# A change to a kernel

A Trainium2 kernel in Tile for eight cores. Each change is traced through the code before it is run; then its result is given, and at the end why.

## The inputs

From the reference program:

~~~python
D_MODEL = 1024
BATCH = 1
SEQ = 1024
DEPTH = 1
HEAD_DIM = 64
A_HEADS = 8
A_KV = 2
A_REP = A_HEADS // A_KV
A_WINDOW = 128
A_BLOCK = 128
B_HEADS = 8
B_KV = 2
B_REP = B_HEADS // B_KV
CMP_LEN = 32
CMP_STRIDE = 16
CMP_HIDDEN = 256
SEL_BLOCK = 64
SEL_TOPN = 16
SEL_Q_CHUNK = 64
B_WINDOW = 512
B_WIN_BLOCK = 128
N_BUCKETS = 32
MAX_EXACT = 16
MAX_DIST = 128
TOTAL_HEADS = A_HEADS + B_HEADS
N_GROUPS = 4
EXPERTS_PER_GROUP = 8
N_EXPERTS = N_GROUPS * EXPERTS_PER_GROUP
TOP_K_IN_GROUP = 2
EXPERT_FF = 512
MOE_BLOCK = 128
RMS_EPS = 1e-5
NEG = -1e30
FORCE = 1e9
A_QW = A_HEADS * HEAD_DIM
A_KVW = A_KV * HEAD_DIM
B_QW = B_HEADS * HEAD_DIM
B_KVW = B_KV * HEAD_DIM
IN_SIZES = (A_QW, A_KVW, A_KVW, B_QW, B_KVW, B_KVW, B_KVW, B_KVW, B_KVW, B_KVW, 3 * B_HEADS, 2 * D_MODEL)
IN_COLS = sum(IN_SIZES)
kernel_name = "hybrid_swa_sink_nsa_hier_moe"
_drawn_inputs = setup_float32
def setup_float32(seed: int = 0) -> dict:
    key = jax.random.key(0)
    keys = iter(jax.random.split(key, 24))
    nrm = lambda shape, scale: jax.random.normal(next(keys), shape, jnp.float32) * scale
    L = DEPTH
    return {
        "x": nrm((BATCH, SEQ, D_MODEL), 1.0),
        "rel_bias": nrm((N_BUCKETS, TOTAL_HEADS), 0.5),
        "norm_mix": 1.0 + nrm((L, D_MODEL), 0.1),
        "w_in": nrm((L, D_MODEL, IN_COLS), D_MODEL ** -0.5),
        "a_sinks": nrm((L, A_HEADS), 0.5),
        "cmp_pos_k": nrm((L, CMP_LEN, HEAD_DIM), 0.5),
        "cmp_w1_k": nrm((L, CMP_LEN * HEAD_DIM, CMP_HIDDEN), (CMP_LEN * HEAD_DIM) ** -0.5),
        "cmp_w2_k": nrm((L, CMP_HIDDEN, HEAD_DIM), CMP_HIDDEN ** -0.5),
        "cmp_pos_v": nrm((L, CMP_LEN, HEAD_DIM), 0.5),
        "cmp_w1_v": nrm((L, CMP_LEN * HEAD_DIM, CMP_HIDDEN), (CMP_LEN * HEAD_DIM) ** -0.5),
        "cmp_w2_v": nrm((L, CMP_HIDDEN, HEAD_DIM), CMP_HIDDEN ** -0.5),
        "w_br_a": nrm((L, A_QW, D_MODEL), A_QW ** -0.5),
        "w_br_b": nrm((L, B_QW, D_MODEL), B_QW ** -0.5),
        "w_out": nrm((L, D_MODEL, D_MODEL), D_MODEL ** -0.5),
        "norm_ffn": 1.0 + nrm((L, D_MODEL), 0.1),
        "w_group": nrm((L, D_MODEL, N_GROUPS), D_MODEL ** -0.5),
        "b_group": nrm((L, N_GROUPS), 0.01),
        "w_expert": nrm((L, D_MODEL, N_EXPERTS), D_MODEL ** -0.5),
        "b_expert": nrm((L, N_EXPERTS), 0.01),
        "w1": nrm((L, N_EXPERTS, D_MODEL, EXPERT_FF), D_MODEL ** -0.5),
        "w3": nrm((L, N_EXPERTS, D_MODEL, EXPERT_FF), D_MODEL ** -0.5),
        "w2": nrm((L, N_EXPERTS, EXPERT_FF, D_MODEL), EXPERT_FF ** -0.5),
        "norm_final": 1.0 + nrm((D_MODEL,), 0.1),
    }
def setup_float32(seed=0):
    import zlib
    import numpy as np
    out = dict(_drawn_inputs(seed))
    spreads = {}
    factors = {'a_sinks': 6.97, 'b_group': 3.968, 'b_expert': 4.384}
    for name, (base, spread) in spreads.items():
        noise = np.random.default_rng([zlib.crc32(name.encode()), seed]).standard_normal(out[name].shape)
        drawn = base * np.exp(spread * noise) if base else spread * noise
        out[name] = __import__('jax').numpy.asarray(drawn.astype(out[name].dtype))
    for name, factor in factors.items():
        out[name] = (out[name] * factor).astype(out[name].dtype)
    return out
def setup_inputs():
    return {k: jnp.asarray(v).astype(jnp.bfloat16) for k, v in setup_float32(0).items()}
~~~

## The kernel

This version passes the check below. Parts that the changes do not touch are left out, as marked.

~~~python
import math
import ml_dtypes
import numpy as np
import concourse.bass as bass
from concourse import mybir
from concourse.libnrt import PhysicalAddress, get_dma_mask_from_physical, logical_to_physical_core_id
BF = mybir.dt.bfloat16
F32 = mybir.dt.float32
I32 = mybir.dt.int32
U32 = mybir.dt.uint32
ALU = mybir.AluOpType
ACTF = mybir.ActivationFunctionType
AX = mybir.AxisListType
GROUPS = [list(range(8))]
NEG = -1e30
EPS = 1e-5
S = 1024
D = 1024
P = 128
DBG = False
CAP = 96
# ... lines 22 to 36 left out
def _constants():
    c = {}
    c["ident"] = _bf(np.eye(128))
    c["flip"] = _bf(np.eye(128)[::-1])
    c["identf"] = np.eye(128, dtype=np.float32)
    n = np.arange(384) - 127
    oh = np.zeros((33, 2, 384), np.float32)
    for which, lim in ((0, 128), (1, 10**6)):
        ok = (n >= 0) & (n < lim)
        oh[_bucket(n)[ok], which, np.arange(384)[ok]] = 1.0
        oh[32, which, ~ok] = NEG
    full = np.concatenate([oh, oh[:, :, ::-1]], axis=1)
# ... lines 49 to 61 left out
    c["iotab"] = _bf(np.tile(np.arange(128), (128, 1)))
# ... lines 63 to 69 left out
def kernel(tc, ins, outs):
    nc = tc.nc
    V, A, G, T, Y = nc.vector, nc.scalar, nc.gpsimd, nc.tensor, nc.sync
# ... lines 73 to 85 left out
    with ExitStack() as top:
        wp = top.enter_context(tc.sbuf_pool(name="weights", bufs=1))
        hold = top.enter_context(tc.sbuf_pool(name="hold", bufs=1))
        es1 = top.enter_context(ExitStack())
        cp = es1.enter_context(tc.sbuf_pool(name="consts", bufs=1))
        hp = es1.enter_context(tc.sbuf_pool(name="post", bufs=1))
# ... lines 92 to 95 left out
        psS = esp.enter_context(tc.psum_pool(name="psS", bufs=2))
        psT = esp.enter_context(tc.psum_pool(name="psT", bufs=2))
        psO = esp.enter_context(tc.psum_pool(name="psO", bufs=2))
        E = mybir.EngineType
        ordered = top.enter_context(ExitStack())
        ordered.enter_context(tc.manual_schedule(engines={E.PE, E.Activation, E.DVE, E.Pool, E.SP}))
# ... lines 102 to 104 left out
        zt = hold.tile([P, D], BF, name="zt")
        V.memset(zt[:], 0.0)
        xts = [xp.tile([P, D], BF, name="xt", bufs=8) for _ in range(8)]
        def load_x(i):
            Y.dma_start(out=xts[i][:], in_=x[0, i * P:(i + 1) * P, :])
        ident = hold.tile([P, P], BF, name="ident")
# ... lines 111 to 119 left out
        mhalf = hold.tile([P, 8], F32, name="mhalf")
        V.memset(mhalf[:], -0.5)
        mhalf2 = cp.tile([P, 1], F32, name="mhalf2")
        onesm = hold.tile([P, P], BF, name="onesm")
        V.memset(onesm[:], 1.0)
        wrb = hold.tile([P, 8, 40], BF, name="wrb")
        V.memset(wrb[:], 0.0)
        rb_b = hold.tile([P, 40], BF, name="rb_b")
        V.memset(rb_b[:], NEG)
# ... lines 129 to 131 left out
        Y.dma_start(out=ident[:], in_=cd["ident"][:, :])
        load_x(1)
        Y.dma_start(out=gnorm[:], in_=ins["norm_mix"][0, :].rearrange("(k p) -> k p", p=P))
        A.activation(out=mhalf2[:], in_=mhalf[:, 0:1], func=ACTF.Square)
        for c0, col in ((64, kcol), (0, kcol + 128)):
            A.dma_start(out=wKV[:, :, c0:c0 + 64], in_=w_in[0, :, bass.ds(col, 64)].rearrange("(k p) c -> p k c", p=P))
# ... lines 138 to 144 left out
        identf = hold.tile([P, P], F32, name="identf")
        Y.dma_start(out=identf[:], in_=cd["identf"][:, :])
# ... lines 147 to 171 left out
        xres = hp.tile([P, D], BF, name="xres")
        gffn = hold.tile([P, D], BF, name="gffn")
        gfin = hold.tile([P, D], BF, name="gfin")
        iota = hold.tile([P, P], F32, name="iota")
        iotab = hold.tile([P, P], BF, name="iotab")
        tri = hold.tile([P, P], BF, name="tri")
        tok = hold.tile([P, 8, 4, 5], BF, name="tok")
        slotc = hold.tile([P, 2], F32, name="slotc")
        def late_loads():
# ... lines 181 to 183 left out
            Y.dma_start(out=iotab[:], in_=cd["iotab"][:, :])
# ... lines 185 to 187 left out
            with nc.allow_non_contiguous_dma("router weights"):
                Y.dma_start(out=wrb[:, :, 0:4], in_=ins["w_group"][0].rearrange("(k p) g -> p k g", p=P))
                Y.dma_start(out=wrb[:, :, 8:40], in_=ins["w_expert"][0].rearrange("(k p) g -> p k g", p=P))
            Y.dma_start(out=rb_b[:, 0:4], in_=ins["b_group"][0, :].partition_broadcast(P))
            Y.dma_start(out=rb_b[:, 8:40], in_=ins["b_expert"][0, :].partition_broadcast(P))
# ... lines 193 to 195 left out
        part0 = nc.dram_tensor("moe_part0", [S + P, 512], BF)
        part1 = nc.dram_tensor("moe_part1", [S + P, 512], BF)
        hn_all = nc.dram_tensor("hn_all", [S, D], BF)
        w1s, w3s, w2s = {}, {}, {}
        nbank = [0]
        def bank(shape, dt):
            nbank[0] += 1
            if nbank[0] % 2:
                return psT.tile(shape, dt, name="st", tag="st")
            return psO.tile(shape, dt, name="ot", tag="ot")
        pw = psS.tile([P, 1024], F32, name="sp")
        def warm(n):
            for _ in range(n):
                T.matmul(pw[:, 0:512], lhsT=zt[:, 0:P], rhs=zt[:, 0:512], start=True, stop=True)
# ... lines 210 to 214 left out
        rps = psS.tile([P, 1024], F32, name="sp")
        onesf = cp.tile([P, P], F32, name="onesf")
        V.memset(onesf[:], 1.0)
        junk2 = hold.tile([P, D], BF, name="junk2")
        junk3 = gffn
        def square(i):
            A.activation(out=junk2[:], in_=xts[i][:], func=ACTF.Square, scale=1.0 / 32.0, accum_out=ss[:, i:i + 1])
        def square_v(i):
            V.scalar_tensor_tensor(out=junk3[:], in0=xts[i][:], scalar=1.0 / 1024.0, in1=xts[i][:], op0=ALU.mult, op1=ALU.mult, accum_out=ss[:, i:i + 1])
        def root(i, n):
            V.tensor_scalar(out=rstd[:, i:i + n], in0=ss[:, i:i + n], scalar1=EPS, scalar2=None, op0=ALU.add)
            G.tensor_tensor(out=rstd[:, i:i + n], in0=rstd[:, i:i + n], in1=mhalf[:, 0:n], op=ALU.pow)
        def spread(i, eng):
            dg = dgs[:, i, :]
            eng.tensor_scalar(out=dg, in0=identf[:], scalar1=rstd[:, i:i + 1], scalar2=None, op0=ALU.mult)
            T.matmul(rps[:, i * P:(i + 1) * P], lhsT=onesf[:], rhs=dg, start=True, stop=True)
        tps = {}
        def turn(i):
            tps[i] = bank([P, 8, P], BF)
            for k in range(8):
                T.transpose(out=tps[i][:, k, :], in_=xts[i][:, k * P:(k + 1) * P], identity=ident[:])
        def keep(i, eng):
            (A.copy if eng is A else V.tensor_copy)(out=xT[:, :, i * P:(i + 1) * P], in_=tps[i][:])
# ... lines 238 to 259 left out
        def gain(w, c0, c1):
            G.tensor_tensor(out=w[:, :, c0:c1], in0=w[:, :, c0:c1], in1=(g8col if w is wQ else gcolf)[:].unsqueeze(2).to_broadcast([P, 8, c1 - c0]), op=ALU.mult)
        def project(h, w, pp=None, ks=range(8)):
            pp = bank([P, 512], F32) if pp is None else pp
            for k in ks:
                T.matmul(pp[:], lhsT=w[:, k, :], rhs=xT[:, k, h * 512:(h + 1) * 512], start=(k == 0), stop=(k == 7))
            return pp
        def keep_rows(dst, pp, lo, n, h):
            V.tensor_tensor(out=dst, in0=pp[lo:lo + n, :], in1=rrow[lo:lo + n, h * 512:(h + 1) * 512], op=ALU.mult)
        def project_t(h, w, m):
            pv = bank([P, 512], F32)
# ... lines 271 to 274 left out
        def keep_t(dst, pv, h, m):
            V.tensor_tensor(out=dst, in0=pv, in1=rstd[:, 4 * h:4 * h + 4].unsqueeze(2).to_broadcast([P, 4, m]), op=ALU.mult)
        for t, val in ((kS, 1.0), (kW, 1.0), (qB, 0.0)):
            G.memset(t[64:96, :], val)
# ... lines 279 to 284 left out
        gp = bank([P, 8], BF)
        T.transpose(out=gp[:], in_=gnorm[:], identity=ident[0:8, 0:8])
        V.tensor_copy(out=gcolf[:], in_=gp[:])
        keep(1, V)
        V.tensor_scalar(out=g8col[:], in0=gcolf[:], scalar1=0.125, scalar2=None, op0=ALU.mult)
# ... lines 290 to 302 left out
        for hh in range(2):
            T.matmul(pw[0:2, hh * 512:hh * 512 + 384], lhsT=relh[:], rhs=distoh[:, hh * 384:(hh + 1) * 384], start=True, stop=True)
        for hh in range(2):
            A.copy(out=br[:, hh, :], in_=pw[0:2, hh * 512:hh * 512 + 384])
# ... lines 307 to 326 left out
        A.copy(out=rrow[:, 0:512], in_=rps[:, 0:512])
        A.copy(out=rrow[:, 512:1024], in_=rps[:, 512:1024])
# ... lines 329 to 332 left out
        for hh in range(2):
            Y.dma_start(out=scr[hh:hh + 1, :], in_=br[hh:hh + 1, hh, :])
        for hh in range(2):
            for dl in range(2):
                src = scr[hh, :]
                Y.dma_start(out=btile[:, hh, (1 - dl) * 128:(2 - dl) * 128],
# ... lines 339 to 342 left out
        def release(dst, src):
            G.tensor_copy(out=dst, in_=src)
# ... lines 345 to 357 left out
        V.tensor_scalar(out=hrstd[:], in0=rstd[:], scalar1=0.5, scalar2=None, op0=ALU.mult)
        V.tensor_copy(out=ccol[:], in_=ccol_b[:])
        V.tensor_copy(out=sinkc[:], in_=sink_b[:])
        V.tensor_scalar(out=nsink[:], in0=sinkc[:], scalar1=-1.0, scalar2=None, op0=ALU.mult)
        V.tensor_scalar(out=qB[64:65, :], in0=kS[64:65, :], scalar1=ccol[64:65, :], scalar2=None, op0=ALU.mult)
        A.activation(out=gate[:], in_=gate[:], func=ACTF.Tanh, scale=0.5)
        V.tensor_scalar(out=gate[:], in0=gate[:], scalar1=1.0, scalar2=0.5, op0=ALU.add, op1=ALU.mult)
        pt = bank([P, 512], BF)
        T.transpose(out=pt[:, 0:32], in_=posn[:], identity=ident[0:32, 0:32])
        for n, t in enumerate((kck, kcv)):
            V.tensor_copy(out=t[0:64, 1024:1056], in_=pt[64 * n:64 * n + 64, 0:32])
            V.tensor_copy(out=t[64:128, 1024:1055], in_=pt[64 * n:64 * n + 64, 1:32])
        mgs = hp.tile([P, 8, 256], BF, name="mgs")
        tg = hp.tile([P, 2048], BF, name="tg")
        def merge_gate(c):
            pg = bank([P, 512], F32)
# ... lines 374 to 376 left out
            for ii in range(2):
                A.activation(out=mgs[:, 2 * c + ii, :], in_=pg[:, ii * 256:(ii + 1) * 256], func=ACTF.Tanh, scale=hrstd[:, 2 * c + ii:2 * c + ii + 1])
        merge_gate(0)
        merge_gate(1)
        esx.close()
        pTp = es1.enter_context(tc.sbuf_pool(name="pT", bufs=1))
        for e in range(3):
            w1s[e] = wp.tile([P, 8, 512], BF, name=f"w1_{e}")
            w3s[e] = wp.tile([P, 8, 512], BF, name=f"w3_{e}")
        def load_w(e, which, src):
            t = (w1s, w2s, w3s)[which - 1][e]
            release(t[0:1, 0, 0:1], src)
            Y.dma_start(out=t[:, :, :], in_=ins[f"w{which}"][0, e].rearrange("(k p) f -> p k f", p=P))
        late_loads()
        for pt_ in (part0, part1):
# ... lines 392 to 395 left out
        def turn_values(kd, v):
            pt = psT.tile([P, 8, 64], BF, name="st", tag="st")
            for i in range(8):
                T.transpose(out=pt[:, i, :], in_=recv[0:64, slot(kd), i * P:(i + 1) * P], identity=ident[0:64, 0:64])
            V.tensor_copy(out=v[:], in_=pt[:])
        csl = slot(1)
        V.tensor_copy(out=kA[0:64, :], in_=recv[64:128, slot(0), :])
        A.copy(out=kck[0:64, 0:1024], in_=recv[64:128, csl, :])
        V.tensor_copy(out=kck[64:128, 0:1023], in_=recv[64:128, csl, 1:1024])
        V.tensor_copy(out=kcv[0:64, 0:1024], in_=recv[0:64, csl, :])
        V.tensor_copy(out=kcv[64:128, 0:1023], in_=recv[0:64, csl, 1:1024])
        G.tensor_copy(out=kS[0:64, :], in_=recv[64:128, slot(2), :])
        G.tensor_copy(out=kW[0:64, :], in_=recv[64:128, slot(3), :])
        w2p = wp.tile([P, 2, 4, D], BF, name="w2p", tag="late")
        w2s[0], w2s[1] = w2p[:, 0], w2p[:, 1]
        osend = hp.tile([P, 8, P], BF, name="osend")
        orecv = hp.tile([P, 2, 8, 64], BF, name="orecv")
# ... lines 413 to 417 left out
        def near(sp, c, n, i, q, k, hh):
            b0 = i + 1 - n // P
            T.matmul(sp[:, c:c + n], lhsT=flip[:], rhs=btile[:, hh, 256 - n:256], start=True, stop=False)
            T.matmul(sp[:, c:c + n], lhsT=q[0:64, i * P:(i + 1) * P], rhs=k[0:64, b0 * P:b0 * P + n], start=False, stop=True)
        oA = psO.tile([P, 8, 64], F32, name="ot", tag="ot")
        def a_scores(g):
            sp = psS.tile([P, 1024], F32, name="sp")
            for ii in range(4):
                i = 4 * g + ii
                if i:
                    near(sp, ii * 256, 256, i, qA, kA, 0)
                else:
                    near(sp, 0, 128, 0, qA, kA, 0)
                    near(sp, 128, 128, 0, qA, kA, 0)
            ng = negA[:, 4 * g:4 * g + 4]
            V.tensor_reduce(out=ng, in_=sp[:].rearrange("p (i n) -> p i n", n=256), axis=AX.X, op=ALU.max, negate=True)
            V.tensor_scalar(out=ng, in0=ng, scalar1=nsink[:], scalar2=None, op0=ALU.min)
            pr = pTp.tile([P, 1024], BF, name="prc", bufs=2)
            for ii in range(4):
                i = 4 * g + ii
                c0 = ii * 256 + (0 if i else 128)
                A.activation(out=pr[:, c0:ii * 256 + 256], in_=sp[:, c0:ii * 256 + 256], func=ACTF.Exp, bias=negA[:, i:i + 1], accum_out=denA[:, i:i + 1])
            return pr
        def a_values(g, pr):
            pt = psT.tile([P, 8, P], BF, name="st", tag="st")
            lo = 0 if g else 1
            for b in range(lo, 8):
                T.transpose(out=pt[:, b, :], in_=pr[:, b * P:(b + 1) * P], identity=ident[:])
            pT = pTp.tile([P, 8, P], BF, name="pT", bufs=3)
            V.tensor_copy(out=pT[:, lo:8], in_=pt[:, lo:8])
# ... lines 448 to 452 left out
        def a_end():
            A.activation(out=es_a[:], in_=negA[:], func=ACTF.Exp, bias=sinkc[:])
            V.tensor_tensor(out=denA[:], in0=denA[:], in1=es_a[:], op=ALU.add)
            V.reciprocal(out=denA[:], in_=denA[:])
            V.tensor_tensor(out=osend[:, :, 0:64], in0=oA[:], in1=denA[:].unsqueeze(2).to_broadcast([P, 8, 64]), op=ALU.mult)
# ... lines 458 to 461 left out
        def compress(kv):
            t = kcv if kv else kck
            ph = phs[kv] = psT.tile([P, 2, 65], F32, name="st", tag="st")
# ... lines 465 to 470 left out
            V.tensor_tensor(out=xh[:, c, :], in0=ph[:, :, 0:63], in1=bcol[:, c].unsqueeze(2).to_broadcast([P, 2, 63]), op=ALU.add)
        def gelu2():
            V.tensor_tensor(out=x2[:], in0=xh[:], in1=xh[:], op=ALU.mult)
            V.tensor_scalar(out=x2[:], in0=x2[:], scalar1=0.044715, scalar2=1.0, op0=ALU.mult, op1=ALU.add)
            V.tensor_tensor(out=x2[:], in0=x2[:], in1=xh[:], op=ALU.mult)
            A.activation(out=x2[:], in_=x2[:], func=ACTF.Tanh, scale=math.sqrt(2.0 / math.pi))
        def gelu2_end():
            V.scalar_tensor_tensor(out=hid[:, :, 0:63], in0=x2[:], scalar=1.0, in1=xh[:], op0=ALU.add, op1=ALU.mult)
            pk = psT.tile([P, 512], F32, name="st", tag="st")
# ... lines 480 to 483 left out
            V.tensor_scalar(out=kcm[:], in0=pk[0:64, 0:64], scalar1=0.5, scalar2=None, op0=ALU.mult)
            for half in range(2):
                A.activation(out=vcm[half * 64:half * 64 + 64, half * 64:half * 64 + 64], in_=pk[0:64, 64:128], func=ACTF.Copy, scale=0.5)
# ... lines 487 to 489 left out
        def compressed_scores():
            sp = psS.tile([P, 1024], F32, name="sp")
            T.matmul(sp[:, 0:512], lhsT=ident[:], rhs=mc[:], start=True, stop=False, skip_group_check=True)
            for i in range(8):
                T.matmul(sp[:, i * 64:(i + 1) * 64], lhsT=qB[0:64, i * P:(i + 1) * P], rhs=kcm[:], start=False, stop=(i == 7), skip_group_check=True)
            s3 = sp[:, 0:512].rearrange("p (i n) -> p i n", n=64)
            V.tensor_reduce(out=neg[:, :, 0], in_=s3, axis=AX.X, op=ALU.max, negate=True)
            V.tensor_scalar(out=neg[:, :, 0], in0=neg[:, :, 0], scalar1=1e20, scalar2=None, op0=ALU.min)
            V.tensor_tensor(out=sc[:], in0=s3, in1=neg[:, :, 0:1].to_broadcast([P, 8, 64]), op=ALU.add)
            A.activation(out=pcs[:], in_=sc[:], func=ACTF.Exp)
        def compressed_turn():
            V.tensor_reduce(out=den[:, :, 0], in_=pcs[:], axis=AX.X, op=ALU.add)
            V.tensor_scalar(out=den[:, :, 0], in0=den[:, :, 0], scalar1=1e-30, scalar2=None, op0=ALU.max)
            pt = psT.tile([P, 4, P], BF, name="st", tag="st")
            for c in range(4):
                T.transpose(out=pt[:, c, :], in_=pcs[:, 2 * c:2 * c + 2, :].rearrange("p i n -> p (i n)"), identity=ident[:])
            A.copy(out=pcT[:], in_=pt[:])
        def score_mm(i, k, wb, edge):
            jlo = max(0, i - wb)
            sp = psS.tile([P, 1024], F32, name="sp")
# ... lines 510 to 512 left out
            near(sp, 0, n, i, qB, k, 1)
            blocks = list(range(b0, i + 1))
            col, j = n, jlo
            while j < i - 1:
                take = min(i - 1 - j, 2 if col == 256 else 4)
                ed = edge and j == i - 4
                T.matmul(sp[:, col:col + take * P], lhsT=qB[0:96, qi], rhs=k[0:96, j * P:(j + take) * P], start=True, stop=not ed)
                if ed:
                    T.matmul(sp[:, col:col + P], lhsT=ident[:], rhs=m4[:], start=False, stop=True)
# ... lines 522 to 524 left out
            return sp, col, blocks
        def score_exp(i, spc, bi):
            sp, col, blocks = spc
            ng = neg[:, i, bi:bi + 1]
            V.tensor_reduce(out=ng, in_=sp[:, 0:col], axis=AX.X, op=ALU.max, negate=True)
            pr = pTp.tile([P, 1024 if bi == 1 else 640], BF, name="prc" if bi == 1 else "pr", bufs=2)
            A.activation(out=pr[:, 0:col], in_=sp[:, 0:col], func=ACTF.Exp, bias=ng, accum_out=den[:, i, bi:bi + 1])
            return pr, blocks
        def turn_probs(pr, blocks):
            pt = psT.tile([P, 8, P], BF, name="st", tag="st")
            for b in range(len(blocks)):
                T.transpose(out=pt[:, b, :], in_=pr[:, b * P:(b + 1) * P], identity=ident[:])
            return pt
        def keep_probs(pt, blocks, eng):
            pT = pTp.tile([P, 8, P], BF, name="pT", bufs=3)
            (A.copy if eng is A else V.tensor_copy)(out=pT[:, 0:len(blocks)], in_=pt[:, 0:len(blocks)])
            return pT
        def values(o, pT, blocks, v):
            for n, j in enumerate(blocks):
                T.matmul(o, lhsT=pT[:, n, :], rhs=v[:, j, :], start=(n == 0), stop=(n == len(blocks) - 1))
        obs = {}
        def b_end(pi):
            i = 2 * pi
            T.matmul(obs[pi][:, :, 0, :], lhsT=pcT[:, pi, :], rhs=vcm[:].rearrange("p (a d) -> p a d", a=2), start=True, stop=True)
            r = ap_.tile([P, 2, 3], F32, name="rg", bufs=2)
            V.reciprocal(out=r[:], in_=den[:, i:i + 2, :])
            V.tensor_tensor(out=r[:], in0=r[:], in1=gate[:, i:i + 2, :], op=ALU.mult)
            ac = ap_.tile([P, 2, 3, 64], F32, name="ac", bufs=2)
            V.tensor_tensor(out=ac[:], in0=obs[pi][:], in1=r[:].unsqueeze(3).to_broadcast([P, 2, 3, 64]), op=ALU.mult)
            eng = V if pi == 3 else G
            eng.tensor_tensor(out=ac[:, :, 0, :], in0=ac[:, :, 0, :], in1=ac[:, :, 1, :], op=ALU.add)
            eng.tensor_tensor(out=osend[:, i:i + 2, 64:128], in0=ac[:, :, 0, :], in1=ac[:, :, 2, :], op=ALU.add)
        p0 = a_scores(0)
        turn_values(0, vA)
        compress(0)
        p1 = a_scores(1)
        turn_values(2, vS)
        turn_values(3, vW)
        a_values(0, p0)
        compress(1)
        gelu2()
        a_values(1, p1)
        wbr = ap_.tile([P, 8, D], BF, name="wbr", tag="big0")
        wout = ap_.tile([P, 8, D], BF, name="wout", tag="big1")
        steps = [lambda s_: None, lambda s_: None, lambda s_: load_m(wbr, 0, "w_br_a", 0, s_), lambda s_: load_m(wbr, 4, "w_br_b", 0, s_),
                 lambda s_: load_m(wout, 0, "w_out", 0, s_), lambda s_: load_m(wout, 4, "w_out", 512, s_),
                 lambda s_: load_w(1, 1, s_), lambda s_: load_w(1, 3, s_)]
        def load_m(t, k0, nm, r0, src):
            release(t[0:1, k0, 0:1], src)
            Y.dma_start(out=t[:, k0:k0 + 4, :], in_=ins[nm][0, r0:r0 + 512].rearrange("(k p) c -> p k c", p=P))
        ps_ = pw_ = None
        for i in range(9):
            if i < 8:
                s_sp = score_mm(i, kS, 7, False)
                if i == 0:
                    gelu2_end()
            if i:
                tS = turn_probs(*ps_)
            if i < 8:
                s_pr = score_exp(i, s_sp, 1)
                if i == 0:
                    a_end()
                if i < 2:
                    load_w(0, 1 + 2 * i, den[0:1, i, 1:2])
                else:
                    steps[i](den[0:1, i, 1:2])
            if i:
                kS_ = keep_probs(tS, ps_[1], V)
            if i < 8:
                w_sp = score_mm(i, kW, 4, True)
            if i:
                tW = turn_probs(*pw_)
                kW_ = keep_probs(tW, pw_[1], A if i in (4, 5, 6, 7) else V)
            if i < 8:
                w_pr = score_exp(i, w_sp, 2)
            if i == 0:
                compressed_scores()
            if i == 1:
                compressed_turn()
            if i:
                pi = (i - 1) // 2
                if i % 2:
                    obs[pi] = psO.tile([P, 2, 3, 64], F32, name="ot", tag="ot")
                values(obs[pi][:, (i - 1) % 2, 1, :], kS_, ps_[1], vS)
                values(obs[pi][:, (i - 1) % 2, 2, :], kW_, pw_[1], vW)
                if i % 2 == 0:
                    b_end(pi)
            if i < 2:
                merge_gate(2 + i)
            if i == 1:
                with tc.collective(replica_groups=GROUPS, shared_outs=[tg[:]], sems=1, stream="mg") as cc:
                    inc = cc.remote_dma_broadcast_einops(tg[:].rearrange("p (r f) -> p r f", r=8), mgs[:], remote_sem=cc.sems[0], rearrange="R p S f -> S p R f")
                    cc.wait_inc(cc.sems[0], inc, acquire=[tg[:]])
            ps_, pw_ = s_pr, w_pr
        dump("osend", osend[:].rearrange("p a b -> p (a b)"))
# ... lines 620 to 626 stand in the diff
        oT = hp.tile([P, 2, 4, P], BF, name="oT")
        for ab in range(2):
            pt = bank([P, 4, P], BF)
            for c in range(4):
# ... lines 631 to 653 stand in the diff
        st2 = hold.tile([P, 8], F32, name="st2")
        for c in range(2):
            cs = slice(c * 512, (c + 1) * 512)
            mo = bank([P, 512], F32)
            for k in range(8):
                T.matmul(mo[:], lhsT=merT[:, k, :], rhs=wout[:, k, cs], start=(k == 0), stop=(k == 7))
            V.scalar_tensor_tensor(out=hres[:, cs], in0=mo[:], scalar=0.5, in1=xres[:, cs], op0=ALU.mult, op1=ALU.add)
# ... lines 661 to 672 stand in the diff
        A.activation(out=hnb[:, 512:1024], in_=hg[:, 512:1024], func=ACTF.Copy, scale=st2[:, 2:3])
        with tc.collective(replica_groups=GROUPS, shared_outs=[hn_all[:, :]], sems=1, stream="hn") as cc:
            inc = cc.remote_dma_broadcast_einops(hn_all[:, :], hnb[:], remote_sem=cc.sems[0], repeat="R p f -> S (R p) f")
            cc.wait_inc(cc.sems[0], inc, acquire=[hn_all[:, :]])
        for e in range(2, 4):
# ... lines 678 to 693 stand in the diff
        lg = mp.tile([P, 40], F32, name="lg")
        V.scalar_tensor_tensor(out=lg[:], in0=pl[:, 0:40], scalar=st2[:, 2:3], in1=rbias[:], op0=ALU.mult, op1=ALU.add)
        g8 = mp.tile([P, 8], F32, name="g8")
        gi8 = mp.tile([P, 8], U32, name="gi8")
        gif = mp.tile([P, 1], F32, name="gif")
        rs = mp.tile([P, 8], F32, name="rs")
        ge = mp.tile([P, 4], F32, name="ge")
        V.max(out=g8[:], in_=lg[:, 0:8])
        V.max_index(out=gi8[:], in_max=g8[:], in_values=lg[:, 0:8])
        V.tensor_copy(out=gif[:], in_=gi8[:, 0:1])
        V.tensor_scalar(out=rs[:, 0:1], in0=g8[:, 0:1], scalar1=-1.0, scalar2=None, op0=ALU.mult)
        A.activation(out=ge[:], in_=lg[:, 0:4], func=ACTF.Exp, bias=rs[:, 0:1], accum_out=rs[:, 1:2])
        gm = mp.tile([P, 4], F32, name="gm")
        V.tensor_scalar(out=gm[:], in0=iota[:, 0:4], scalar1=gif[:], scalar2=NEG, op0=ALU.not_equal, op1=ALU.mult)
        em = mp.tile([P, 32], F32, name="em")
        V.tensor_tensor(out=em[:].rearrange("p (g e) -> p g e", e=8), in0=lg[:, 8:40].rearrange("p (g e) -> p g e", e=8),
                        in1=gm[:].unsqueeze(2).to_broadcast([P, 4, 8]), op=ALU.add)
        e8 = mp.tile([P, 8], F32, name="e8")
        ei8 = mp.tile([P, 8], U32, name="ei8")
        eif = mp.tile([P, 2], F32, name="eif")
        V.max(out=e8[:], in_=em[:])
        V.max_index(out=ei8[:], in_max=e8[:], in_values=em[:])
        V.tensor_copy(out=eif[:], in_=ei8[:, 0:2])
        V.tensor_tensor(out=rs[:, 2:3], in0=e8[:, 1:2], in1=e8[:, 0:1], op=ALU.subtract)
        A.activation(out=rs[:, 3:4], in_=rs[:, 2:3], func=ACTF.Exp)
        V.scalar_tensor_tensor(out=rs[:, 4:5], in0=rs[:, 3:4], scalar=1.0, in1=rs[:, 1:2], op0=ALU.add, op1=ALU.mult)
        V.reciprocal(out=rs[:, 5:6], in_=rs[:, 4:5])
        V.tensor_tensor(out=rs[:, 6:7], in0=rs[:, 5:6], in1=rs[:, 3:4], op=ALU.mult)
        wmine = mp.tile([P, 2, 32], F32, name="wmine")
        wall = mp.tile([P, 8, 2, 32], F32, name="wall")
        w2nd = mp.tile([P, 2, 32], F32, name="w2nd")
        V.tensor_scalar(out=wmine[:, 1, :], in0=iota[:, 0:32], scalar1=eif[:, 0:1], scalar2=None, op0=ALU.is_equal)
        V.tensor_scalar(out=w2nd[:, 1, :], in0=iota[:, 0:32], scalar1=eif[:, 1:2], scalar2=None, op0=ALU.is_equal)
        V.tensor_scalar(out=w2nd[:, 0, :], in0=w2nd[:, 1, :], scalar1=rs[:, 6:7], scalar2=None, op0=ALU.mult)
        V.scalar_tensor_tensor(out=wmine[:, 0, :], in0=wmine[:, 1, :], scalar=rs[:, 5:6], in1=w2nd[:, 0, :], op0=ALU.mult, op1=ALU.add)
        V.tensor_tensor(out=wmine[:, 1, :], in0=wmine[:, 1, :], in1=w2nd[:, 1, :], op=ALU.add)
        dump("wmine", wmine[:].rearrange("p a b -> p (a b)"))
# ... lines 731 to 738 stand in the diff
        own = bass.ds(pid * 4, 4)
        V.tensor_copy(out=mkb[:], in_=wall[:, :, 1, own])
        pc = ps.tile([P, 512], F32, name="pb", bufs=2)
        T.matmul(pc[:, 0:32], lhsT=tri[:], rhs=mkb[:].rearrange("p t e -> p (t e)"), start=True, stop=False, skip_group_check=True)
        for t in range(7):
            T.matmul(pc[:, 4 * t + 4:32].rearrange("p (t e) -> p t e", e=4), lhsT=onesm[:],
                     rhs=mkb[:, t:t + 1, :].to_broadcast([P, 7 - t, 4]), start=False, stop=(t == 6), skip_group_check=True)
        V.tensor_scalar(out=mkn[:], in0=wall[:, :, 1, own], scalar1=1.0, scalar2=1e6, op0=ALU.subtract, op1=ALU.mult)
        V.tensor_copy(out=wl[:], in_=wall[:, :, 0, own])
        pos = mp.tile([P, 32], F32, name="pos")
# ... lines 749 to 769 stand in the diff
                gi = mp.tile([CAP, 1], I32, name="gi", bufs=4)
                V.tensor_tensor(out=gi[:], in0=ix[:, 0:1], in1=ix[:, 1:2], op=ALU.add)
                xg = mp.tile([CAP, D], BF, name="xg", bufs=4)
                G.indirect_dma_start(out=xg[:], out_offset=None, in_=hn_all[:, :], in_offset=bass.IndirectOffsetOnAxis(ap=gi[:], axis=0))
                sf = mp.tile([CAP, 1], F32, name="sf", bufs=4)
                si = mp.tile([CAP, 1], I32, name="si", bufs=4)
                ws = mp.tile([CAP, 1], F32, name="ws", bufs=4)
                V.scalar_tensor_tensor(out=sf[:], in0=ix[:, 2:3], scalar=slotc[0:CAP, 1:2], in1=gi[:], op0=ALU.mult, op1=ALU.add)
                V.tensor_scalar(out=si[:], in0=sf[:], scalar1=slotc[0:CAP, 0:1], scalar2=None, op0=ALU.add)
                V.tensor_tensor(out=ws[:], in0=ix[:, 3:4], in1=ix[:, 4:5], op=ALU.add)
                sis.append(si)
# ... lines 781 to 812 stand in the diff
                        V.tensor_scalar(out=y[:], in0=py[0:CAP, :], scalar1=wss[e][:], scalar2=None, op0=ALU.mult)
                    else:
                        A.activation(out=y[:], in_=py[0:CAP, :], func=ACTF.Copy, scale=wss[e][:])
# ... lines 816 to 825 stand in the diff
        warm = ps.tile([P, 512], F32, name="p1", bufs=1)
        for _ in range(24):
            T.matmul(warm[:], lhsT=ys[-1][:, 0:P], rhs=ys[-1][:], start=True, stop=True)
        cnt = nc.values_load(nri[0:1, 0:1], min_val=0, max_val=1024)
        with tc.If(cnt > CAP):
            with tc.For_i(CAP, cnt, CAP):
                V.tensor_scalar(out=pos[:], in0=pos[:], scalar1=float(CAP), scalar2=None, op0=ALU.subtract)
                moe_round()
        every = mp.tile([P, 2, 8, 512], BF, name="every")
        with tc.collective(replica_groups=GROUPS, shared_outs=[every[:]], sems=2, stream="rs") as cc:
            for c in range(2):
                inc = cc.remote_dma_broadcast_einops(every[:, c], parts[c][0:S, :], remote_sem=cc.sems[c], rearrange="R (S p) d -> S p R d", sizes={"p": P})
                cc.wait_inc(cc.sems[c], inc, acquire=[every[:, c]])
        hg2 = mp.tile([P, D], F32, name="hg2")
        for c in range(2):
            cs = slice(c * 512, (c + 1) * 512)
            for r in range(8):
                T.matmul(pes[c][:], lhsT=ident[:], rhs=every[:, c, r, :], start=False, stop=(r == 7))
            A.activation(out=junk2[:, cs], in_=pes[c][:], func=ACTF.Square, scale=1.0 / 32.0, accum_out=st2[:, 3 + c:4 + c])
            if c:
                V.scalar_tensor_tensor(out=st2[:, 5:6], in0=st2[:, 3:4], scalar=EPS, in1=st2[:, 4:5], op0=ALU.add, op1=ALU.add)
            V.tensor_tensor(out=hg2[:, cs], in0=pes[c][:], in1=gfin[:, cs], op=ALU.mult)
        G.tensor_tensor(out=st2[:, 5:6], in0=st2[:, 5:6], in1=mhalf[:, 0:1], op=ALU.pow)
        obs2 = [mp.tile([P, 512], BF, name=f"ob{c}") for c in range(2)]
        V.tensor_scalar(out=obs2[0][:], in0=hg2[:, 0:512], scalar1=st2[:, 5:6], scalar2=None, op0=ALU.mult)
        A.activation(out=obs2[1][:], in_=hg2[:, 512:1024], func=ACTF.Copy, scale=st2[:, 5:6])
        with tc.collective(replica_groups=GROUPS, shared_outs=[fin[:]], sems=2, stream="fin") as cc:
            for arm in tc.SwitchCoreId([E.Pool], n=128):
                first = arm.logical - arm.logical % 8
                phys = [logical_to_physical_core_id(first + r, arm.node_id_4) for r in range(8)]
                me = arm.logical % 8
                if me:
                    pa = PhysicalAddress.from_phys(phys[0], node_id=arm.node_id_4)
                    for c in range(2):
                        cc.remote_dma(fin[:, c, me, :], obs2[c][:], remote_sem=cc.sems[c], pid=pa.pnc, routing_id=pa.rid,
                                      dma_engine_mask=get_dma_mask_from_physical(phys[me], phys[0]))
                else:
                    got = sum(bin(get_dma_mask_from_physical(phys[r], phys[0])).count("1") for r in range(1, 8))
                    cc.wait_entry_barrier(synchronizes=[fin[:]])
                    for c in range(2):
                        cc.wait_inc(cc.sems[c], got, acquire=[fin[:, c]])
        ov = out[0].rearrange("(t p) d -> p t d", p=P)
        for c in range(2):
            cs = slice(c * 512, (c + 1) * 512)
            (A if c else Y).dma_start(out=ov[:, 0, cs], in_=obs2[c][:])
        for c in range(2):
            cs = slice(c * 512, (c + 1) * 512)
            Y.dma_start(out=ov[:, 1:4, cs], in_=fin[:, c, 1:4, :])
            A.dma_start(out=ov[:, 4:8, cs], in_=fin[:, c, 4:8, :])
~~~

## The check

Each version is built for the chip and then run in the instruction-level simulator with its race detector on. The run must end, and the outputs must be finite and agree with the reference within bounds. A version can fail by a data race, a semaphore race, a deadlock, NaN or inf, wrong values, a read of memory that it has not written, or a refusal by the build. The simulator fills memory that was never written with NaN and refuses most reads of bytes that still belong to an earlier tile. Tile gives a tile its slot at its first write; tiles of one tag take their slots in the order in which the code first writes them, while other ready work may be reordered; a deadlock over slots is found when the kernel is built.

## Change 1, to the kernel above

~~~diff
--- before.py
+++ after.py
@@ -620,7 +620,9 @@
         with tc.collective(replica_groups=GROUPS, shared_outs=[orecv[:]], sems=1) as cc:
             inc = cc.remote_dma_broadcast_einops(orecv[:], osend[:].rearrange("p s (a f) -> p s a f", a=2), remote_sem=cc.sems[0], rearrange="R p S a f -> S p a R f")
             cc.wait_inc(cc.sems[0], inc, acquire=[orecv[:]])
-        ordered.close()
+        pw = psT.tile([P, 512], F32, name="st", tag="st")
+        for _ in range(10):
+            T.matmul(pw[:], lhsT=ident[:], rhs=osend[:, 0:4, :].rearrange("p a b -> p (a b)"), start=True, stop=True)
         for which, e in ((1, 2), (3, 2)):
             load_w(e, which, orecv[0:1, 0, 0, 0:1])
         load_w(0, 2, orecv[0:1, 0, 0, 0:1])
@@ -631,23 +633,24 @@
                 T.transpose(out=pt[:, c, :], in_=orecv[:, ab, 2 * c:2 * c + 2, :].rearrange("p r f -> p (r f)"), identity=ident[:])
             (A.copy if ab else V.tensor_copy)(out=oT[:, ab], in_=pt[:])
         merT = hp.tile([P, 8, P], BF, name="merT")
-        ya = psS.tile([P, 1024], F32, name="sp")
-        yb = psS.tile([P, 1024], F32, name="sp")
+        yab = [psS.tile([P, 2, 512], F32, name="sp") for _ in range(2)]
         for c in range(2):
             cs = slice(c * 512, (c + 1) * 512)
+            for ab in range(2):
+                for k in range(4):
+                    T.matmul(yab[c][:, ab, :], lhsT=oT[:, ab, k, :], rhs=wbr[:, 4 * ab + k, cs], start=(k == 0), stop=(k == 3))
+        wr = hold.tile([P, 8, 40], F32, name="wr")
+        rbias = hold.tile([P, 40], F32, name="rbias")
+        G.tensor_copy(out=wr[:], in_=wrb[:])
+        G.tensor_copy(out=rbias[:], in_=rb_b[:])
+        for c in range(2):
+            gab = hp.tile([P, 2, 512], BF, name="gab", bufs=2)
+            for ab in range(2):
+                V.scalar_tensor_tensor(out=gab[:, ab, :], in0=tg[:, ab * 1024 + c * 512:ab * 1024 + (c + 1) * 512], scalar=1.0, in1=yab[c][:, ab, :], op0=ALU.add, op1=ALU.mult)
+            pt = bank([P, 4, P], F32)
             for k in range(4):
-                T.matmul(ya[:, cs], lhsT=oT[:, 0, k, :], rhs=wbr[:, k, cs], start=(k == 0), stop=(k == 3))
-            for k in range(4):
-                T.matmul(yb[:, cs], lhsT=oT[:, 1, k, :], rhs=wbr[:, 4 + k, cs], start=(k == 0), stop=(k == 3))
-            ma = hp.tile([P, 512], F32, name="ma")
-            mb = hp.tile([P, 512], F32, name="mb")
-            mer = hp.tile([P, 512], BF, name="mer", bufs=2)
-            V.scalar_tensor_tensor(out=ma[:], in0=tg[:, cs], scalar=1.0, in1=ya[:, cs], op0=ALU.add, op1=ALU.mult)
-            V.scalar_tensor_tensor(out=mb[:], in0=tg[:, 1024 + c * 512:1536 + c * 512], scalar=1.0, in1=yb[:, cs], op0=ALU.add, op1=ALU.mult)
-            V.tensor_tensor(out=mer[:], in0=ma[:], in1=mb[:], op=ALU.add)
-            pt = bank([P, 4, P], BF)
-            for k in range(4):
-                T.transpose(out=pt[:, k, :], in_=mer[:, k * P:(k + 1) * P], identity=ident[:])
+                for ab in range(2):
+                    T.matmul(pt[:, k, :], lhsT=gab[:, ab, k * P:(k + 1) * P], rhs=ident[:], start=(ab == 0), stop=(ab == 1))
             A.copy(out=merT[:, c * 4:c * 4 + 4, :], in_=pt[:])
         hres = hold.tile([P, D], F32, name="hres")
         hg = hold.tile([P, D], F32, name="hg")
@@ -661,12 +664,17 @@
             A.activation(out=junk2[:, cs], in_=hres[:, cs], func=ACTF.Square, scale=1.0 / 32.0, accum_out=st2[:, c:c + 1])
             V.tensor_tensor(out=hg[:, cs], in0=hres[:, cs], in1=gffn[:, cs], op=ALU.mult)
         dump("hres", hres[:])
-        G.tensor_tensor(out=st2[:, 2:3], in0=st2[:, 0:1], in1=st2[:, 1:2], op=ALU.add)
-        G.tensor_scalar(out=st2[:, 2:3], in0=st2[:, 2:3], scalar1=EPS, scalar2=None, op0=ALU.add)
+        V.scalar_tensor_tensor(out=st2[:, 2:3], in0=st2[:, 0:1], scalar=EPS, in1=st2[:, 1:2], op0=ALU.add, op1=ALU.add)
         G.tensor_tensor(out=st2[:, 2:3], in0=st2[:, 2:3], in1=mhalf[:, 0:1], op=ALU.pow)
         es1.close()
         mp = top.enter_context(tc.sbuf_pool(name="moe", bufs=1, reuse_waits="tile"))
         ps = top.enter_context(tc.psum_pool(name="ps_m", bufs=1))
+        hnT = mp.tile([P, 8, P], F32, name="hnT")
+        for hh in range(2):
+            pt = ps.tile([P, 4, P], F32, name="pb", bufs=2)
+            for c in range(4):
+                T.transpose(out=pt[:, c, :], in_=hg[:, (hh * 4 + c) * P:(hh * 4 + c + 1) * P], identity=identf[:])
+            (V.tensor_copy if hh else A.copy)(out=hnT[:, hh * 4:hh * 4 + 4, :], in_=pt[:])
         hnb = mp.tile([P, D], BF, name="hnb")
         fin = mp.tile([P, 2, 8, 512], BF, name="fin")
         V.tensor_scalar(out=hnb[:, 0:512], in0=hg[:, 0:512], scalar1=st2[:, 2:3], scalar2=None, op0=ALU.mult)
@@ -678,16 +686,6 @@
             w2s[e] = mp.tile([P, 4, D], BF, name=f"w2_{e}")
         w1s[3] = mp.tile([P, 8, 512], BF, name="w1_3")
         w3s[3] = mp.tile([P, 8, 512], BF, name="w3_3")
-        wr = mp.tile([P, 8, 40], F32, name="wr")
-        G.tensor_copy(out=wr[:], in_=wrb[:])
-        rbias = mp.tile([P, 40], F32, name="rbias")
-        G.tensor_copy(out=rbias[:], in_=rb_b[:])
-        hnT = mp.tile([P, 8, P], F32, name="hnT")
-        for hh in range(2):
-            pt = ps.tile([P, 4, P], F32, name="pb", bufs=2)
-            for c in range(4):
-                T.transpose(out=pt[:, c, :], in_=hg[:, (hh * 4 + c) * P:(hh * 4 + c + 1) * P], identity=identf[:])
-            (V.tensor_copy if hh else A.copy)(out=hnT[:, hh * 4:hh * 4 + 4, :], in_=pt[:])
         pl = ps.tile([P, 512], F32, name="pb", bufs=2)
         for k in range(8):
             T.matmul(pl[:, 0:40], lhsT=hnT[:, k, :], rhs=wr[:, k, :], start=(k == 0), stop=(k == 7))
@@ -731,8 +729,6 @@
         with tc.collective(replica_groups=GROUPS, shared_outs=[wall[:]], sems=1, stream="wr") as cc:
             inc = cc.remote_dma_broadcast_einops(wall[:], wmine[:], remote_sem=cc.sems[0], repeat="R p a f -> S p R a f")
             cc.wait_inc(cc.sems[0], inc, acquire=[wall[:]])
-        load_w(1, 2, wall[0:1, 0, 0, 0:1])
-        load_w(2, 2, wall[0:1, 0, 0, 0:1])
         mkb = mp.tile([P, 8, 4], BF, name="mkb")
         mkn = mp.tile([P, 8, 4], F32, name="mkn")
         wl = mp.tile([P, 8, 4], F32, name="wl")
@@ -749,21 +745,17 @@
         V.tensor_tensor(out=pos[:], in0=pc[:, 0:32], in1=mkn[:].rearrange("p t e -> p (t e)"), op=ALU.add)
         V.tensor_copy(out=tok[:, :, :, 3], in_=wl[:])
         V.tensor_tensor(out=tok[:, :, :, 4], in0=wl[:], in1=tok[:, :, :, 3], op=ALU.subtract)
-        pn = ps.tile([P, 512], F32, name="pb", bufs=2)
-        for t in range(8):
-            T.matmul(pn[:, 0:4], lhsT=onesm[:], rhs=mkb[:, t, :], start=(t == 0), stop=(t == 7))
-        cmax = mp.tile([P, 1], F32, name="cmax")
-        V.tensor_reduce(out=cmax[:], in_=pn[:, 0:4], axis=AX.X, op=ALU.max)
+        parts = (part0, part1)
         nri = mp.tile([P, 1], I32, name="nri")
-        V.tensor_copy(out=nri[:], in_=cmax[:])
-        parts = (part0, part1)
         def moe_round(first=False):
             ys, sis, wss, xgs = [], [], [], []
+            posb = mp.tile([P, 8, 4], BF, name="posb")
+            V.tensor_copy(out=posb[:], in_=pos[:].rearrange("p (t e) -> p t e", e=4))
             for e in range(4):
                 oh = mp.tile([P, 8, CAP], BF, name="oh", bufs=2)
                 pi = ps.tile([P, 512], F32, name="pb", bufs=2)
+                V.tensor_tensor(out=oh[:], in0=iotab[:, 0:CAP].unsqueeze(1).to_broadcast([P, 8, CAP]), in1=posb[:, :, e:e + 1].to_broadcast([P, 8, CAP]), op=ALU.is_equal)
                 for t in range(8):
-                    V.tensor_scalar(out=oh[:, t, :], in0=iotab[:, 0:CAP], scalar1=pos[:, 4 * t + e:4 * t + e + 1], scalar2=None, op0=ALU.is_equal)
                     T.matmul(pi[0:CAP, 0:5], lhsT=oh[:, t, :], rhs=tok[:, t, e, :], start=(t == 0), stop=(t == 7))
                 ix = mp.tile([CAP, 5], F32, name="ix", bufs=4)
                 V.tensor_copy(out=ix[:], in_=pi[0:CAP, 0:5])
@@ -781,32 +773,24 @@
                 wss.append(ws)
                 xgs.append(xg)
             if first:
+                load_w(1, 2, gi[0:1, 0:1])
+                load_w(2, 2, gi[0:1, 0:1])
                 load_w(3, 1, xgs[3][0:1, 0:1])
                 load_w(3, 3, xgs[3][0:1, 0:1])
                 load_w(3, 2, xgs[3][0:1, 0:1])
-            for e in range(4):
-                xgT = mp.tile([P, 8, CAP], BF, name="xgT", bufs=2)
-                pt = ps.tile([P, 8, P], BF, name="pb", bufs=2)
-                for k in range(8):
-                    T.transpose(out=pt[:, k, 0:CAP], in_=xgs[e][:, k * P:(k + 1) * P], identity=ident[0:CAP, 0:CAP])
-                V.tensor_copy(out=xgT[:, 0:4], in_=pt[:, 0:4, 0:CAP])
-                A.copy(out=xgT[:, 4:8], in_=pt[:, 4:8, 0:CAP])
-                p1 = ps.tile([P, 512], F32, name="p1", bufs=1)
-                p3 = ps.tile([P, 512], F32, name="p3", bufs=1)
-                for w, pp in ((w1s[e], p1), (w3s[e], p3)):
-                    for f in range(4):
-                        for k in range(8):
-                            T.matmul(pp[:, f * CAP:(f + 1) * CAP], lhsT=w[:, k, f * P:(f + 1) * P], rhs=xgT[:, k, :],
-                                     start=(k == 0), stop=(k == 7))
-                th = mp.tile([P, 4 * CAP], F32, name="th", bufs=2)
-                A.activation(out=th[:], in_=p1[:, 0:4 * CAP], func=ACTF.Tanh, scale=0.5)
-                V.scalar_tensor_tensor(out=th[:], in0=th[:], scalar=1.0, in1=p1[:, 0:4 * CAP], op0=ALU.add, op1=ALU.mult)
-                hT = mp.tile([P, 4 * CAP], BF, name="hT", bufs=2)
-                V.scalar_tensor_tensor(out=hT[:], in0=th[:], scalar=0.5, in1=p3[:, 0:4 * CAP], op0=ALU.mult, op1=ALU.mult)
+            if first:
+                pn = ps.tile([P, 512], F32, name="pb", bufs=2)
+                for t in range(8):
+                    T.matmul(pn[:, 0:4], lhsT=onesm[:], rhs=mkb[:, t, :], start=(t == 0), stop=(t == 7))
+                cmax = mp.tile([P, 1], F32, name="cmax")
+                V.tensor_reduce(out=cmax[:], in_=pn[:, 0:4], axis=AX.X, op=ALU.max)
+                V.tensor_copy(out=nri[:], in_=cmax[:])
+            hTs = {}
+            def second(e):
                 for c in range(2):
                     py = ps.tile([P, 512], F32, name="py", bufs=2)
                     for f in range(4):
-                        T.matmul(py[0:CAP, :], lhsT=hT[:, f * CAP:(f + 1) * CAP], rhs=w2s[e][:, f, c * 512:(c + 1) * 512],
+                        T.matmul(py[0:CAP, :], lhsT=hTs[e][:, f * CAP:(f + 1) * CAP], rhs=w2s[e][:, f, c * 512:(c + 1) * 512],
                                  start=(f == 0), stop=(f == 3))
                     y = mp.tile([CAP, 512], BF, name="y", bufs=4)
                     if c:
@@ -816,10 +800,35 @@
                     G.indirect_dma_start(out=parts[c][:, :], out_offset=bass.IndirectOffsetOnAxis(ap=sis[e][:], axis=0), in_=y[:], in_offset=None,
                                          compute_op=ALU.add)
                     ys.append(y)
-                if first:
-                    V.memset(fin[:, e // 2, 4 * (e % 2):4 * (e % 2) + 4, :], 0.0)
+                if first and e < 3:
+                    V.memset(fin[:].rearrange("p c r f -> p (c r) f")[:, (0, 6, 11)[e]:(6, 11, 16)[e], :], 0.0)
+            for e in range(4):
+                xgT = mp.tile([P, 8, CAP], BF, name="xgT", bufs=2)
+                pt = ps.tile([P, 8, P], BF, name="pb", bufs=2)
+                for k in range(8):
+                    T.transpose(out=pt[:, k, 0:CAP], in_=xgs[e][:, k * P:(k + 1) * P], identity=ident[0:CAP, 0:CAP])
+                V.tensor_copy(out=xgT[:, 0:4], in_=pt[:, 0:4, 0:CAP])
+                A.copy(out=xgT[:, 4:8], in_=pt[:, 4:8, 0:CAP])
+                def first_layer(w, pp):
+                    for f in range(4):
+                        for k in range(8):
+                            T.matmul(pp[:, f * CAP:(f + 1) * CAP], lhsT=w[:, k, f * P:(f + 1) * P], rhs=xgT[:, k, :],
+                                     start=(k == 0), stop=(k == 7))
+                p1 = ps.tile([P, 512], F32, name="p1", bufs=1)
+                first_layer(w1s[e], p1)
+                th = mp.tile([P, 4 * CAP], F32, name="th", bufs=2)
+                A.activation(out=th[:], in_=p1[:, 0:4 * CAP], func=ACTF.Tanh, scale=0.5)
+                V.scalar_tensor_tensor(out=th[:], in0=th[:], scalar=1.0, in1=p1[:, 0:4 * CAP], op0=ALU.add, op1=ALU.mult)
+                if e:
+                    second(e - 1)
+                p3 = ps.tile([P, 512], F32, name="p3", bufs=1)
+                first_layer(w3s[e], p3)
+                hT = hTs[e] = mp.tile([P, 4 * CAP], BF, name="hT", bufs=2)
+                V.scalar_tensor_tensor(out=hT[:], in0=th[:], scalar=0.5, in1=p3[:, 0:4 * CAP], op0=ALU.mult, op1=ALU.mult)
+            second(3)
             return ys
         ys = moe_round(True)
+        ordered.close()
         pes = [ps.tile([P, 512], F32, name="pe", bufs=2) for _ in range(2)]
         for c in range(2):
             T.matmul(pes[c][:], lhsT=identf[:], rhs=hres[:, c * 512:(c + 1) * 512], start=True, stop=False)
~~~

### Trace

1. The hunks, in the diff's order.
 - `ordered.close()` moves from after the `orecv` collective to after `ys = moe_round(True)`. A `pw` tile of tag "st" takes ten matmuls.
 - `ya`/`yb` become `yab`, tag "sp", [P,2,512] F32. `wr` and `rbias` move to `hold`. `gab` (BF, 2 bufs) replaces `ma`, `mb`, `mer`. `pt` becomes F32 and is filled by accumulating matmuls.
 - The `st2` sum becomes one V instruction.
 - `hnT` and its transposes move ahead of `hnb`.
 - `load_w(1,2)` and `load_w(2,2)` now hang on `gi`. `pn`, `cmax` and the `nri` write move into `moe_round`.
 - `oh` is built from `posb` in one instruction.
 - The expert loop is skewed by `second(e)`, and the `fin` memsets are resplit.

2. Fill matmuls. `T.matmul(pw[:], lhsT=ident[:], rhs=osend[:, 0:4, :]...)` has 4·128 = 512 moving columns, all BF, and 512 F32 = 2048 bytes, one bank. Does it read unwritten bytes of `osend`? `a_end` writes columns 0:64 of all eight blocks; `b_end(0..3)` write 64:128 of blocks 0..7. Both stand earlier. The outgoing broadcast only reads `osend`. Rebinding `pw` affects `warm(n)` and the `br` lines, whose printed uses are earlier. No later instruction needs `pw`, so its slot is released after the tenth matmul.

3. Branch products. `yab[c]` is 2·512·4 = 4096 bytes, two banks, so two tiles fill the same four banks as two old "sp" tiles. For c=0: ab=0 uses `oT[:,0,k]` with `wbr[:,k,0:512]`, ab=1 uses `oT[:,1,k]` with `wbr[:,4+k,0:512]`, each in its own bank with start at k=0. c=1 fills the second tile. These are the old operands. The earlier "sp" scores were read by V and A before this point.

4. Merge. `tg[:, ab*1024 + c*512 : ab*1024 + (c+1)*512]` gives 0:512, 512:1024 for ab=0 and 1024:1536, 1536:2048 for ab=1, as before. One operand is PSUM, one SBUF, so V is allowed it.
 Does `start=(ab == 0)` damage neighbours in `pt`? [P,4,P] F32 is 2048 bytes, one bank. The Trainium skill's PSUM page says that a first matmul clears the written bits of the whole bank, not the data. Order is k=0: ab 0 start, ab 1 add; then k=1: start clears bits, ab 1 adds where k=1's columns were just set; last k=3 likewise. Each pair finishes before the next start, and matmuls complete in program order by that skill's TensorE page. No open group loses its bits. The product with `ident` is `gab` transposed, so the sum is the old `mer` transposed.

5. Rounding here: each half is rounded to bf16 before the F32 add, then `merT` rounds again. The old path rounded the sum once. The extra error is of bf16 size in a value that is bf16 anyway. It could only matter at a near tie of the router; nothing printed shows one.

6. `wr`, `rbias`. They copy `wrb` and `rb_b`, both in `hold`, both memset and then loaded in `late_loads()`, called well before. Both new tiles are SBUF, legal for Pool. Space: `hold` gains 1280 + 160 = 1440 bytes, `mp` loses the same; `hp` loses 2048+2048+2048 and gains 4096, a drop of 2048. `posb` adds 64 bytes to `mp`. The growth is small.

7. `st2[:,2:3]` becomes (st2[0]+EPS)+st2[1], the same value as the two Pool instructions; then `pow` on Pool. The dependency between engines is tracked by Tile.

8. `hnT` earlier. It needs `hg` and `identf`, both in `hold` and written. It takes "pb" slots 0 and 1; then `pl`, `pc`, four `pi`, `pn` and four `pt` follow. Each is read by a copy, a reduce or a vector instruction before the second next "pb" is written. PSUM total: pb 2, p1 1, p3 1, py 2, pe 2 = 8 banks, unchanged. Does an `mp` tile overwrite a live `es1` tile? `reuse_waits="tile"` names a wait per tile, and all `es1` accessors precede in program order.

9. The longer manual order. A cycle would need an instruction waiting for one written later. Are there slots whose old tile is read later than the new tile's first write?
 - `hT`, 2 bufs: hT(0) is read by `second(0)` in trip 1, before hT(1) is written; hT(2) needs hT(0)'s slot in trip 2, and its readers are done. hT(3) is read by `second(3)` at the end.
 - `p1`, 1 buf: p1(0) is read by the tanh and V in trip 0; p1(1) comes after. `p3`: read by the `hT` line before the next trip's write.
 - `y`, 4 bufs: e=2 reuses e=0's two slots, whose scatters were issued in trip 1 on Pool.
 - `xg`, `si`, `ws`, `gi`: four slots, four tiles a round.
 - `xgT`, 2 bufs: `first_layer` reads it within its own trip.
 No later instruction is needed by an earlier one.

10. Collectives `hn` and `wr` now lie in the manual order. If their waits hold Pool, is the matching send behind one? In each, the broadcast stands before its own `wait_inc`, and all cores run the same order, so every core sends before it waits. Their `sems`, increments and `acquire` lists are untouched.

11. `load_w(1, 2, gi[0:1,0:1])`: `gi` is the e=3 tile, written in the loop above. `release` converts one int32 into `w2s[1][0:1,0,0:1]`, then the SP load overwrites it; Tile orders the two writes. `second(1)` comes later. w2s[2] is made in `for e in range(2, 4)`, before use. On Pool these releases follow the gathers and precede the scatters.

12. `posb`. Does bf16 break the comparison? Integers to 256 are exact; larger ones round to at least 256, never to 0..95. Unrouted entries are near -1e6. Later rounds subtract 96 in the F32 `pos` first, then convert again. Index `4*t+e` equals `[t,e]` of the view. Shapes are [P,8,96] on all operands.

13. `nri` is written only `if first`, and `values_load(nri)` follows `moe_round(True)`. `mkb` is still intact.

14. `fin` memsets: rows 0:6, 6:11, 11:16 of the 16 (c r) rows, at e=0,1,2; every row is covered. The scatter adds keep the order e0c0, e0c1, ... e3c1 on Pool, with `sis[e]` and `wss[e]` of the same e.

15. Weighing. No certain fault appears. The riskiest new access is the accumulating pair into one bank of `pt`; the loop order `for k` outside `for ab` closes it. The long manual order closes on the slot counts in step 9. What remains is the extra bf16 rounding and builder behaviour not printed. The forecast is a pass.

Verdict before the run: it passes the check (chance of passing: 80 in 100).

### Result

The version passed the check.

## Why change 1 passed

A near version read memory that it had not written, or went out of bounds:

~~~text
concourse.bass_interp.WorkerFailure: Worker process crashed during simulation: 2 (exit code 1), 3 (exit code 1), 4 (exit code 1), 5 (exit code 1), 6 (exit code 1), 7 (exit code 1), 8 (exit code 1)
Worker 2 raised RuntimeError: Attempt to read data for sbuf tensor fin_1354 (id: 156) accessed memory that's potentially conflicting with
- xres_198 (line 172, id: 39)
- btile_237 (line 257, id: 74)
- mgs_516 (line 370, id: 77)
~~~

From that version to this one:

~~~diff
--- before.py
+++ after.py
@@ -801,4 +801,6 @@
                                          compute_op=ALU.add)
                     ys.append(y)
+                if first and e < 3:
+                    V.memset(fin[:].rearrange("p c r f -> p (c r) f")[:, (0, 6, 11)[e]:(6, 11, 16)[e], :], 0.0)
             for e in range(4):
                 xgT = mp.tile([P, 8, CAP], BF, name="xgT", bufs=2)
~~~

The easiest place to break was `fin`, a [P, 2, 8, 512] bf16 tile in the pool opened after `es1.close()`, over bytes that earlier belonged to `xres`, `btile` and `mgs`. The old loop cleared it with `V.memset(fin[:, e // 2, 4 * (e % 2):...` at the end of each expert. The change drops that line and puts the memset into `second(e)`: rows 0:6, 6:11 and 11:16 of the 16 (c r) rows at e = 0, 1, 2, all reached because `second(e - 1)` runs in trips 1 to 3.

The near version lacks exactly those two lines. Its message names `fin` on a read that conflicts with `xres`, `btile` and `mgs`. The crashed workers are 2 to 8. Likely worker 1 is the core with `me` equal to 0, whose `fin` rows 1 to 7 are filled by the peers. The other cores take the `if me:` arm, write nothing into their own `fin`, yet all run `Y.dma_start(out=ov[:, 1:4, cs], in_=fin[:, c, 1:4, :])`. The memset is their only local write.

The deciding rule is the check's refusal to read bytes still belonging to an earlier tile; the message shows it applied.

The bank shared by the pairs in `pt` stays right because `for ab` is innermost.

The trace in hindsight. Step 14 decided it: "every row is covered" is correct, 6 + 5 + 5 = 16, though it did not say that seven cores read `fin` with no other write to it. Step 15 ranked `pt` as the riskiest access; the near run shows that the removed and replaced memset deserved that place.

Step 10's supposition, "If their waits hold Pool", is not so for `wait_inc` itself, but its reason, "every core sends before it waits", still carries. By default `wait_inc` executes nothing; this core's later accesses to the acquired buffers wait for the count. The conclusion stands.

Step 8's `reuse_waits` reading and step 5's tie in the router rested on a guess. The pass settles slots, build and accuracy for these inputs in the simulator; nothing here ran on a chip.

To carry over. When a loop is reordered and an initialising memset moves with it, list every core's reads of that buffer and recount that the new slices, on the trips that really run, cover them all, especially on cores that no peer writes to.
